# A change to a kernel

A Trainium2 kernel in raw Bass. Each change is traced through the code before it is run; then its result is given, and at the end why.

## The inputs

From the reference program:

~~~python
D_MODEL = 1024
BATCH = 1
SEQ = 512
DEPTH = 2
DEC_BATCH = 8
DEC_SEQ = 8
PAST_LEN = 4096
PAGE_SIZE = 128
N_A_LAYERS = (DEPTH + 1) // 2
N_C_LAYERS = DEPTH // 2
POOL_WINDOWS = (2, 4, 8, 16)
POOL_GROUPS = len(POOL_WINDOWS)
POOL_WIDTH = D_MODEL // 2
POOL_GW = POOL_WIDTH // POOL_GROUPS
POOL_BUF = max(POOL_WINDOWS) - 1
MLSTM_HEADS = 4
MLSTM_WIDTH = D_MODEL // 2
MLSTM_HD = MLSTM_WIDTH // MLSTM_HEADS
MLSTM_CHUNK = 64
CONV_W = 4
MIX_A = POOL_WIDTH + MLSTM_WIDTH
IN_A = 2 * POOL_WIDTH + 5 * MLSTM_WIDTH + 2 * MLSTM_HEADS
NSA_HEADS = 16
NSA_HD = D_MODEL // NSA_HEADS
NSA_KV = 4
NSA_REP = NSA_HEADS // NSA_KV
NSA_WIDTH = NSA_HEADS * NSA_HD
KVW = NSA_KV * NSA_HD
IN_C = NSA_WIDTH + 6 * KVW + 3 * NSA_HEADS + NSA_WIDTH
CMP_STRIDE = 16
CMP_BLOCK = 2 * CMP_STRIDE
SEL_BLOCK = 64
SEL_TOP = 16
WINDOW = 512
ROPE_THETA = 500000.0
ROPE_DIM = NSA_HD // 4
Q_BLOCK = 16
NEG = -1e30
FORCE = 1e4
EPS = 1e-6
kernel_name = "hybrid_pool_mlstm_nsa_decode_step"
~~~

The reference program's inputs, by name, type and shape:

~~~text
x_prompt: float32 [1, 512, 1024]
x_sample: float32 [8, 8, 1024]
c_prompt: float32 [1, 1024]
c_sample: float32 [8, 1024]
state_pool: float32 [1, 8, 15, 512]
state_conv: float32 [1, 8, 3, 1024]
state_C: float32 [1, 8, 4, 128, 128]
state_n: float32 [1, 8, 4, 128]
state_m: float32 [1, 8, 4]
cache_cmp_k: float32 [1, 320, 128, 4, 64]
cache_cmp_v: float32 [1, 320, 128, 4, 64]
cache_sel_k: float32 [1, 320, 128, 4, 64]
cache_sel_v: float32 [1, 320, 128, 4, 64]
cache_win_k: float32 [1, 8, 512, 4, 64]
cache_win_v: float32 [1, 8, 512, 4, 64]
page_table: int32 [8, 32]
a_norm: float32 [1, 1024]
a_ada_w: float32 [1, 1024, 3072]
a_ada_b: float32 [1, 3072]
a_w_in: float32 [1, 1024, 3592]
a_b_if: float32 [1, 8]
a_pool_w: float32 [1, 4, 128, 128]
a_pool_scale: float32 [1, 512]
a_conv_w: float32 [1, 4, 1024]
a_conv_b: float32 [1, 1024]
a_head_norm: float32 [1, 512]
a_w_out: float32 [1, 1024, 1024]
c_norm: float32 [1, 1024]
c_ada_w: float32 [1, 1024, 3072]
c_ada_b: float32 [1, 3072]
c_w_in: float32 [1, 1024, 3632]
c_b_gate: float32 [1, 48]
c_cmp_k_pos: float32 [1, 32]
c_cmp_k_w1: float32 [1, 64, 64]
c_cmp_k_b1: float32 [1, 64]
c_cmp_k_w2: float32 [1, 64, 64]
c_cmp_v_pos: float32 [1, 32]
c_cmp_v_w1: float32 [1, 64, 64]
c_cmp_v_b1: float32 [1, 64]
c_cmp_v_w2: float32 [1, 64, 64]
c_w_out: float32 [1, 1024, 1024]
final_norm: float32 [1024]
~~~

## The kernel

This version passes the check below. Parts that the changes do not touch are left out, as marked.

~~~python
from contextlib import ExitStack
import numpy as np
import concourse.bass as bass
from concourse import mybir
F32 = mybir.dt.float32
I32 = mybir.dt.int32
ALU = mybir.AluOpType
ACT = mybir.ActivationFunctionType
AX = mybir.AxisListType
P = 128
D = 1024
KT = D // P
TP = 512
NB = 8
TS = 8
NS = NB * TS
NT = TP + NS
# ... lines 18 to 22 left out
R = 4
# ... lines 24 to 30 left out
NC_P = 32
NEG = -1e30
EPS = 1e-6
# ... lines 34 to 37 left out
CL = 3 + TP
CS = 3 + TS
RING = 3
CHUNK = 512
CONST = {}
def const_array():
    parts, at = [], 0
    def put(name, a):
        nonlocal at
        full = np.zeros((P, a.shape[1]), np.float32)
        full[:a.shape[0]] = a
        CONST[name] = (at, a.shape[1])
        parts.append(full)
        at += a.shape[1]
    i = np.arange(P)
    put("causal_keep", (i[:, None] <= i[None, :]).astype(float))
    s = np.arange(NS)
    put("block_keep", ((s[:, None] // TS == s[None, :] // TS) & (s[:, None] <= s[None, :])).astype(float))
    put("batch_rows", (s[:, None] // TS == np.arange(NB)[None, :]).astype(float))
    put("head_rows", np.repeat(np.eye(H), P, axis=1))
    seg = np.ones(NT)
    seg[0] = 0
    seg[TP::TS] = 0
# ... lines 61 to 67 stand in the diff
    def rope(pos):
        ang = pos.astype(np.float32)[None, :] * freq[:, None]
        c, sn = np.cos(ang.astype(np.float64)), np.sin(ang.astype(np.float64))
        n = pos.size
        cos, sin = np.ones((DH, n)), np.zeros((DH, n))
# ... lines 73 to 75 left out
    tok = np.concatenate([np.arange(TP), PAST + np.tile(np.arange(TS), NB)])
# ... lines 77 to 79 left out
    swap = np.zeros((P, P))
# ... lines 81 to 122 left out
    return np.concatenate(parts, axis=1).astype(np.float32)
SMALL = {}
def small_array(v):
    parts, at = [], 0
    def put(name, a):
        nonlocal at
        a = np.asarray(a).reshape(a.shape[0], -1)
        full = np.zeros((P, a.shape[1]), np.float32)
        full[:a.shape[0]] = a
        SMALL[name] = (at, a.shape[1])
        parts.append(full)
        at += a.shape[1]
# ... lines 135 to 159 left out
    return np.concatenate(parts, axis=1)
# ... lines 161 to 182 left out
W_ADA_A, W_QK, W_POOL, W_GATE, W_V, W_O, W_Z = (0, 1, 2, 3, 6, 7), 4, 8, 10, 12, 14, 16
W_ADA_C, W_OUT_A = (9, 11, 13, 15, 17, 18), 19
W_CC, W_KK, W_VV, W_Q, W_ZC, W_OUT_C, W_END = 21, 22, 23, 24, 26, 28, 30
# ... lines 186 to 199 left out
def build(nc, v):
    with ExitStack() as ctx:
        def sbuf(name, cols, dt=F32, parts=P):
# ... lines 203 to 209 stand in the diff
        wring_ = sbuf("wring", RING * KT * CHUNK)
        pages = sbuf("pages", NB * PAGES, I32, 2)
        AN = (nc.sbuf_bytes_remaining // 4) & ~63
# ... lines 213 to 218 stand in the diff
        modC = mods[:, 216:432].rearrange("p (k b) -> p k b", b=9)
        def sm(name):
            o, w = SMALL[name]
            return small[:, o:o + w]
        top = [0]
        def take(cols):
            o = top[0]
            top[0] += cols
            assert top[0] <= AN, (top[0], AN)
            return arena[:, o:o + cols]
        ada_a, ada_c = [(w, "A", n) for n, w in enumerate(W_ADA_A)], [(w, "A", n) for n, w in enumerate(W_ADA_C)]
        plan_a = ada_a[0:4] + [(W_QK + n // 4, "F", n) for n in range(8)] + ada_a[4:6]
# ... lines 231 to 234 left out
        plan_ao = [(W_OUT_A + n // 4, "F", n) for n in range(8)]
        plan_c = [(W_CC, "T", n) for n in range(5)] + [(W_KK, "F", n) for n in range(4)]
        plan_c += [(W_VV, "T", n) for n in range(5)] + [(W_Q + n // 4, "F", n) for n in range(8)]
        plan_c += [(W_ZC + n // 4, "F", n) for n in range(8)] + [(None, "N", n) for n in range(5)]
        plan_co = [(W_OUT_C + n // 4, "F", n) for n in range(8)]
        unit_end, u = {}, 0
        first_unit = {}
        for name, plan in (("a", plan_a), ("ao", plan_ao), ("c", plan_c), ("co", plan_co)):
            first_unit[name] = u
            for chunk, _, _ in plan:
                u += 1
                unit_end[chunk] = u
        proj_done, proj_evac = sem("proj_done"), sem("proj_evac")
        ada_parts = sem("ada_parts")
        w_ready = [sem(f"w_ready{i}") for i in range(RING)]
        sent = [0]
# ... lines 251 to 262 stand in the diff
                if parts_at[0] is None:
                    return
                n, out = parts_at[0]
# ... lines 266 to 272 stand in the diff
                u = first_unit[name] + i
                if chunk is not None and chunk not in seen:
                    seen.add(chunk)
                    pe.wait_ge(w_ready[chunk % RING], 16 * (chunk // RING + 1))
                if ready is not None:
                    ready(i, add_parts)
                if u >= 3:
# ... lines 280 to 285 stand in the diff
                                         start=(k < 4), stop=(k >= 4), skip_group_check=True)
                    last.then_inc(ada_main, 1)
                    add_parts()
                    parts_at[0] = (parts, samp)
                    parts += 1
                    if between is not None:
                        between(i)
                    continue
# ... lines 294 to 299 stand in the diff
                        if k == 2:
                            add_parts()
                elif kind == "T":
                    m = P if index < 4 else NS
                    for k in range(KT):
                        last = pe.matmul(main[0:m, :], moving[k][:, index * P:index * P + m], w[:, k, :],
# ... lines 306 to 308 left out
                elif name == "a":
# ... lines 310 to 314 left out
                    for k in range(KT):
                        last = pe.matmul(samp[0:H, 0:NS], narrow[:, k, H * index:H * index + H], moving[k][:, TP:NT],
                                         start=(k == 0), stop=(k == KT - 1))
                else:
                    m = P if index < 4 else NS
                    for k in range(KT):
                        last = pe.matmul(main[0:m, 0:48], moving[k][:, index * P:index * P + m], narrow[:, k, 8:56],
                                         start=(k == 0), stop=(k == KT - 1))
                last.then_inc(proj_done, 1)
                if between is not None:
                    between(i)
# ... lines 326 to 332 stand in the diff
        def ca(name, parts=P):
            o, w = CONST[name]
            return constA[0:parts, o:o + w]
        qk_ = take(KT * NT)
        qk = qk_.rearrange("p (k n) -> p k n", k=KT)
        yp = take(4 * NT).rearrange("p (k n) -> p k n", k=4)
        va = take(5 * H * 129).rearrange("p (t h e) -> p t h e", t=5, h=H)
        og = take(4 * NT).rearrange("p (k n) -> p k n", k=4)
        ig, fx = take(NT), take(NT)
        mark_a = top[0]
        csil32 = take(KT * 32).rearrange("p (k b) -> p k b", k=KT)
        adap = take(CHUNK)
# ... lines 345 to 351 stand in the diff
        ztmp = std
        pstage = take(4 * 9 * 15).rearrange("p (k b j) -> p k b j", k=4, b=9)
        cstage = take(KT * 9 * 3).rearrange("p (k b j) -> p k b j", k=KT, b=9)
# ... lines 355 to 359 left out
        class Norm:
            def __init__(self, name, mod, norm, h, sq, std, am):
                self.mod, self.norm, self.h, self.sq, self.std, self.am = mod, norm, h, sq, std, am
                self.squared, self.summed, self.rooted = sem(name + "_squared"), sem(name + "_summed"), sem(name + "_rooted")
                self.scaled, self.h_prompt, self.h_sample = sem(name + "_scaled"), sem(name + "_hp"), sem(name + "_hs")
        def norm_act(act, n):
            act.activation(n.sq, xT_[:, :], ACT.Square).then_inc(n.squared, 1)
            act.wait_ge(n.summed, 1)
            act.activation(n.std[:, 0:TP], ps[:, 6, :], ACT.Sqrt, scale=1.0 / D, bias=eps[:, 0:1])
            act.activation(n.std[:, TP:NT], ps[:, 7, 0:NS], ACT.Sqrt, scale=1.0 / D, bias=eps[:, 0:1]).then_inc(n.rooted, 1)
        def norm_act_prompt(act, n):
            act.wait_ge(n.scaled, 2)
            for k in range(KT):
                act.activation(n.h[:, k, 0:TP], n.h[:, k, 0:TP], ACT.Identity,
                               scale=n.am[:, k, 0:1], bias=n.mod[:, k, 0:1]).then_inc(n.h_prompt, 1)
        def norm_pe(pe, n):
            pe.wait_ge(n.squared, 1)
            sq = n.sq.rearrange("p (k n) -> p k n", k=KT)
            for k in range(KT):
                pe.matmul(ps[:, 6, :], ones, sq[:, k, 0:TP], start=(k == 0), stop=(k == KT - 1))
            for k in range(KT):
                last = pe.matmul(ps[:, 7, 0:NS], ones, sq[:, k, TP:NT], start=(k == 0), stop=(k == KT - 1))
            last.then_inc(n.summed, 1)
        def norm_dve(dve, n, mod_evac=0):
            dve.wait_ge(n.rooted, 1)
            dve.reciprocal(n.std, n.std)
            dve.drain()
            dve.tensor_tensor(n.h, xT, n.std.unsqueeze(1).to_broadcast([P, KT, NT]), ALU.mult).then_inc(n.scaled, 1)
            if mod_evac:
                dve.wait_ge(proj_evac, mod_evac)
            dve.scalar_tensor_tensor(out=n.am, in0=n.mod[:, 8:16, :], scalar=1.0,
                                     in1=n.norm.unsqueeze(2).to_broadcast([P, KT, 9]), op0=ALU.add, op1=ALU.mult).then_inc(n.scaled, 1)
            dve.drain()
            hs = n.h[:, :, TP:NT].rearrange("p k (b t) -> p k b t", b=NB)
            dve.tensor_tensor(hs, hs, n.am[:, :, 1:9].unsqueeze(3).to_broadcast([P, KT, NB, TS]), ALU.mult)
            dve.drain()
            dve.tensor_tensor(hs, hs, n.mod[:, 0:8, 1:9].unsqueeze(3).to_broadcast([P, KT, NB, TS]),
                              ALU.add).then_inc(n.h_sample, 1)
        nA = Norm("normA", modA, sm("a_norm"), hT, qk_, std, amod)
        csil_zero, csilu_done = sem("csil_zero"), sem("csilu_done")
        pads_done, conv_done, conv_free = sem("pads_done"), sem("conv_done"), sem("conv_free")
        pool_mm, gate_done = sem("pool_mm"), sem("gate_done")
        pool_in, pool_out, out_staged, outs = sem("pool_in"), sem("pool_out"), sem("out_staged"), sem("outs")
        n_outs = [0]
        def store(eng, dst, src):
            n_outs[0] += 16
            eng.dma_start(dst, src).then_inc(outs, 16)
# ... lines 407 to 418 stand in the diff
                send_weights(sp, W_OUT_A + 2)
                sp.wait_ge(out_staged, 2)
                store(sp, v["conv_out"], cstage)
                store(sp, v["pool_out"], pstage)
                sp.wait_ge(outs, n_outs[0])
            @block.gpsimd
# ... lines 425 to 432 stand in the diff
                    if i == 0:
                        pe.wait_ge(csilu_done, 1)
                    if i == 1:
# ... lines 436 to 442 stand in the diff
                    if plan_a[i] in mix_after:
                        g = mix_after.index(plan_a[i])
                        pe.wait_ge(pool_in, g + 1)
                        if g >= 1:
                            pe.wait_ge(pool_out, g)
                        d = dbuf[:, g % 2, :]
# ... lines 449 to 458 stand in the diff
                norm_act(act, nA)
                u0 = first_unit["a"]
# ... lines 461 to 466 left out
                def evac_ada(i, index, mod, bias):
# ... lines 468 to 470 left out
                    act.wait_ge(ada_main, n + 1)
                    act.activation(adap, main, ACT.Copy).then_inc(ada_parts, 1)
                    act.wait_ge(proj_done, u0 + i + 1)
                    for ct in range(4):
# ... lines 475 to 480 stand in the diff
                act.wait_ge(pads_done, 3)
                for i, (chunk, kind, index) in enumerate(plan_a):
                    if i < 4:
                        continue
                    if kind == "A":
                        ours = chunk in W_ADA_A
                        evac_ada(i, index, modA if ours else modC, sm("a_ada_b" if ours else "c_ada_b"))
                        conv_silu(i)
                        continue
# ... lines 490 to 514 left out
                    else:
                        row, bias = (ig, sm("b_i")) if index == 0 else (fx, sm("b_f"))
                        act.activation(row[0:H, 0:TP], main[0:H, :], ACT.Identity, bias=bias[0:H, :])
                        last = act.activation(row[0:H, TP:NT], samp[0:H, 0:NS], ACT.Identity, bias=bias[0:H, :])
                    last.then_inc(proj_evac, 1)
                    conv_silu(i)
# ... lines 521 to 528 stand in the diff
                cb = sm("conv_b")
                dve.tensor_copy(qkE[:, :, CL:].rearrange("p k (b j) -> p k b j", b=NB)[:, :, :, 0:3], conv0)
                dve.tensor_copy(xpE[:, :, PL:].rearrange("p k (b j) -> p k b j", b=NB)[:, :, :, 0:15], pool0)
                dve.wait_ge(pads_done, 3)
                def conv(i):
                    dve.wait_ge(proj_evac, u0 + pos_a[W_QK + i // 4, i] + 1)
# ... lines 535 to 537 left out
                    xp_ = qkE[:, i, 0:CL]
# ... lines 539 to 553 left out
                def pool(g):
                    w = POOL_W[g]
                    dve.wait_ge(proj_evac, u0 + pos_a[W_POOL, g] + 1)
# ... lines 557 to 559 left out
                    for n in range(g + 1):
# ... lines 561 to 563 left out
                        lo = 2 * step - 1
# ... lines 565 to 579 left out
                def pool_gate(g):
                    dve.wait_ge(pool_mm, g + 1)
                    dve.wait_ge(proj_evac, u0 + pos_a[W_GATE, g] + 1)
# ... lines 583 to 595 left out
                dve.tensor_copy(cstage[:, :, 1:9, :], qkE[:, :, CL:].rearrange("p k (b j) -> p k b j", b=NB)[:, :, :, TS:CS]).then_inc(out_staged, 1)
                dve.tensor_copy(pstage[:, :, 0, :], xpE[:, :, TP:PL])
                dve.tensor_copy(pstage[:, :, 1:9, :], xpE[:, :, PL:].rearrange("p k (b j) -> p k b j", b=NB)[:, :, :, TS:PS]).then_inc(out_staged, 1)
                for i in range(4):
                    dve.wait_ge(proj_evac, u0 + pos_a[W_Z, i] + 1)
                    dve.tensor_tensor(og[:, i, :], og[:, i, :], ztmp, ALU.mult).then_inc(gate_done, 1)
# ... lines 602 to 624 left out
        in_c, zeroed = sem("in_c"), sem("zeroed")
        pe_m, act_m, dve_m = sem("pe_mlstm"), sem("act_mlstm"), sem("dve_mlstm")
        hs4 = range(H)
        PE = Order(["stats"] + [("kt", h) for h in hs4] + [n for h in hs4 for n in
                   [("bc", h)] + [("s", h, i) for i in range(5)] + [("pv", h, i) for i in range(5)] + [("cp", h)]
                   + [("cs", h, i) for i in range(3)]] + [("ht", h) for h in hs4])
# ... lines 631 to 641 left out
        with nc.Block() as block:
            @block.sync
            def _(sp):
                sp.dma_start(caug[:, :, :, 0:HD].rearrange("p b h e -> p (b h) e"), v["state_C"]).then_inc(in_c, 16)
                sp.wait_ge(dve_m, DV["staged"])
                sp.wait_ge(act_m, AC[("cp", H - 1)])
                store(sp, v["C_s"], caug[:, :, :, 0:HD].rearrange("p b h e -> p (b h) e"))
                store(sp, v["C_p"], cst[:, :, 0:HD])
                store(sp, v["n_out"], nst)
                store(sp, v["m_out"], mst)
                sp.wait_ge(outs, n_outs[0])
            @block.gpsimd
            def _(pool):
                pool.memset(stat_in, 0.0)
                pool.memset(stats_, 1.0)
                pool.memset(hm_, 1.0)
                pool.memset(den, 1.0)
                pool.memset(qz, 0.0).then_inc(zeroed, 1)
            @block.tensor
            def _(pe):
# ... lines 662 to 672 left out
                for h in hs4:
# ... lines 674 to 679 left out
                    for st in range(5):
                        if h or st >= 2:
                            pe.wait_ge(dve_m, DV[("p", h, st - 2)] if st >= 2 else DV[("p", h - 1, 4)])
                        lo, hi = (st * P, TP) if st < 4 else (TP, NT)
# ... lines 684 to 724 left out
            def _(act):
# ... lines 726 to 728 left out
                act.activation(t0, t0, ACT.Ln, bias=ones[0:H, 0:1]).then_inc(act_m, AC.one("ln"))
# ... lines 730 to 748 left out
                act.activation(ssq, ssq, ACT.Sqrt, scale=1.0 / HD, bias=eps[:, 0:1]).then_inc(act_m, AC.one("root"))
            @block.vector
            def _(dve):
# ... lines 752 to 780 left out
                dve.tensor_copy(mst[:, 1:9], t1[:, TP + TS - 1:NT:TS]).then_inc(dve_m, DV.one("rows"))
# ... lines 782 to 799 left out
                def weights(h, st):
# ... lines 801 to 854 left out
                dve.tensor_reduce(ssq, sq3, AX.X, ALU.add).then_inc(dve_m, DV.one("squares"))
# ... lines 856 to 858 left out
                dve.tensor_tensor(hm3, hm3, ssq.unsqueeze(2).to_broadcast([P, 5 * H, HD]), ALU.mult).then_inc(dve_m, DV.one("hm"))
# ... lines 860 to 866 left out
        def residual(dve, name, mod, count):
            for i in range(count):
                main, samp = banks(name, i)
                dve.wait_ge(proj_done, first_unit[name] + i + 1)
                s8 = samp[:, TP - HT:HT].rearrange("p (b t) -> p b t", b=NB)
                xs8 = xT[:, i, TP:NT].rearrange("p (b t) -> p b t", b=NB)
                for out, lo, hi in ((main, 0, HT), (samp, HT, TP)):
                    dve.scalar_tensor_tensor(out=xT[:, i, lo:hi], in0=out[:, 0:hi - lo], scalar=mod[:, 16 + i, 0:1], in1=xT[:, i, lo:hi],
                                             op0=ALU.mult, op1=ALU.add)
# ... lines 876 to 892 stand in the diff
        vv_ = take(5 * 512)
        vv = vv_.rearrange("p (t c) -> p t c", t=5)
        zT = take(KT * NT).rearrange("p (k n) -> p k n", k=KT)
# ... lines 896 to 921 left out
        narrow = narrow_.rearrange("p (k c) -> p k c", k=KT)
# ... lines 923 to 933 left out
        hC = hC_.rearrange("p (k n) -> p k n", k=KT)
        stdC = take(NT)
        amC = take(KT * 9).rearrange("p (k b) -> p k b", k=KT)
        t2 = pooled_[:, 0:NT]
        def cc_(name, parts=P):
            o, w = CONST[name]
            return constC[0:parts, o - BASE_C:o - BASE_C + w]
# ... lines 941 to 947 stand in the diff
        rope_tile = [kk[:, n, :] for n in range(4)] + [qT[:, n, :] for n in range(8)]
        u0c = first_unit["c"]
        with nc.Block() as block:
            @block.sync
            def _(sp):
                sp.dma_start(constD, v["constD"]).then_inc(in_d, 16)
                sp.dma_start(constC, v["constC"]).then_inc(in_d, 16)
                sp.dma_start(ktmp_[:, 0:320], v["pool_masks"]).then_inc(in_d, 16)
                sp.dma_start(narrow_, v["narrow"]).then_inc(in_d, 16)
                send_weights(sp, W_OUT_C)
                sp.wait_ge(proj_evac, u0c + 5)
                store(sp, v["cc_p"], ccz)
                store(sp, v["cc_s"], cczs[0:NS, :])
                sp.wait_ge(proj_evac, u0c + 14)
# ... lines 962 to 966 left out
            @block.gpsimd
            def _(pool):
                pool.memset(gates_, 0.0)
                pool.memset(qblk, 0.0)
                pool.memset(w1b, 0.0)
# ... lines 972 to 981 stand in the diff
                        pe.wait_ge(proj_evac, u0c + i)
                        if n:
# ... lines 984 to 996 stand in the diff
                    m = P if index < 4 else NS
                    if chunk in (W_CC, W_VV):
                        out = vv[:, index, :] if chunk == W_VV else (ccz[:, index, :] if index < 4 else cczs)
                        last = act.activation(out[0:m, :], main[0:m, :], ACT.Copy)
                    elif chunk is None:
                        last = act.activation(gates[0:m, index, :], main[0:m, 0:48], ACT.Copy)
                    else:
                        z = chunk in (W_ZC, W_ZC + 1)
                        out = kk[:, index, :] if chunk == W_KK else (zT if z else qT)[:, index, :]
# ... lines 1006 to 1008 left out
                    last.then_inc(proj_evac, 1)
                act.wait_ge(gate_sum, 1)
# ... lines 1011 to 1017 stand in the diff
                    for lh in range(2):
                        dve.tensor_scalar(wpos[:, x, lh, :], cc_("sub_rows"), sm("pos" + name)[:, lh:lh + 1], None, ALU.mult)
                    dve.tensor_scalar(wpool[:, x, :], pool_lo, sm("pos" + name)[:, 0:1], None, ALU.mult)
                    dve.drain()
                    dve.scalar_tensor_tensor(out=wpool[:, x, :], in0=pool_hi, scalar=sm("pos" + name)[:, 1:2],
                                             in1=wpool[:, x, :], op0=ALU.mult, op1=ALU.add)
                    for g in range(2):
                        rows = slice(g * DH, g * DH + DH)
                        dve.tensor_copy(w1b[rows, x, rows], sm("w1" + name)[rows, :])
                        dve.tensor_copy(w2b[rows, x, rows], sm("w2" + name)[rows, :])
# ... lines 1028 to 1031 left out
                for n in range(12):
# ... lines 1033 to 1042 left out
                    dve.tensor_tensor(tile, tile, t2, ALU.add).then_inc(roped, 1)
# ... lines 1044 to 1052 left out
                dve.wait_ge(proj_evac, u0c + len(plan_c))
                dve.tensor_tensor(gates, gates, sm("b_gate").unsqueeze(1).to_broadcast([P, 5, 48]), ALU.add).then_inc(gate_sum, 1)
# ... lines 1055 to 1082 left out
        pe_p, act_p, dve_p = sem("pe_pcmp"), sem("act_pcmp"), sem("dve_pcmp")
# ... lines 1084 to 1086 left out
        with nc.Block() as block:
            @block.tensor
            def _(pe):
# ... lines 1090 to 1110 left out
            def _(act):
                act.wait_ge(pe_p, PE2["hidk"])
                compress_act_hidden(act, 0, NC_P, 1).then_inc(act_p, AC2.one("hk"))
                act.wait_ge(pe_p, PE2["hidv"])
                compress_act_hidden(act, 1, NC_P, 7).then_inc(act_p, AC2.one("hv"))
                act.wait_ge(pe_p, PE2["vc"])
                act.activation(vcP, ps[0:2 * NC_P, 5, 0:P], ACT.Copy).then_inc(act_p, AC2.one("vcs"))
            @block.vector
            def _(dve):
# ... lines 1120 to 1163 left out
        in_pm = sem("in_prompt_masks")
        pe_a, act_a, dve_a = sem("pe_attn"), sem("act_attn"), sem("dve_attn")
# ... lines 1166 to 1200 left out
        pe_c, act_c, dve_c = sem("pe_cmp"), sem("act_cmp"), sem("dve_cmp")
        cring_slots = [spare[:, 0:SLOT], spare[:, SLOT:2 * SLOT], ccz_, constC[:, 0:SLOT]]
        cring = [slot.rearrange("p (q c) -> p q c", q=GP) for slot in cring_slots]
        c_in = [[sem(f"c_in_{eng}{s}") for s in range(CR)] for eng in ("sp", "pool")]
# ... lines 1205 to 1324 left out
        def prompt_max(dve, i):
# ... lines 1326 to 1329 left out
            for h in range(2):
                dve.tensor_tensor_reduce(Pb[:, b, h, 0:(t + 1) * P], ps[:, SB + h, 0:(t + 1) * P], causal4[:, (3 - t) * P:TP],
                                         -1.0, 3.0e38, ALU.add, ALU.min, negm[:, b, h:h + 1]).then_inc(dve_a, DV3.one(("m", i, h)))
# ... lines 1333 to 1343 left out
        def prompt_cmp_mask(dve, gp):
            dve.wait_ge(pe_a, PE3["sc%d" % gp])
            add = pcmp_add.rearrange("p (t n) -> p t n", t=4).unsqueeze(1).to_broadcast([P, R, 4, NC_P])
# ... lines 1347 to 1349 left out
            last.then_inc(dve_a, DV3.one("ca%d" % gp))
# ... lines 1351 to 1372 left out
        def prompt_gate(dve, u):
            last_step = max(i for i in ends_unit if ends_unit[i] == u)
            dve.wait_ge(pe_a, PE3[("pv", last_step)])
            dve.tensor_tensor(zT[:, u, 0:TP], ps[:, OB, :], zT[:, u, 0:TP], ALU.mult).then_inc(dve_a, DV3.one(("o", u)))
# ... lines 1377 to 1522 left out
        def dve_keys(dve, n, swapped_weights):
            x = ps[:, XB, 0:2 * NCMP].rearrange("p (c n) -> p c n", c=2)
            turn = cd("cmp_sin" if swapped_weights else "cmp_cos").unsqueeze(1).to_broadcast([P, 2, NCMP])
            if swapped_weights:
# ... lines 1527 to 1529 left out
                dve.tensor_tensor(kcT[:, :, 0:NCMP], kcT[:, :, 0:NCMP], ktmp[:, :, 0:NCMP], ALU.add).then_inc(dve_c, DC_.one(("kcb", n)))
# ... lines 1531 to 1552 left out
        def dve_select(dve, n):
            dve.wait_ge(pe_c, PC_["imp", n])
            dve.tensor_tensor(score, ps[:, XB, 192:192 + NSEL], cd("force"), ALU.add).then_inc(dve_c, DC_.one(("imp", n)))
# ... lines 1556 to 1593 left out
        kv_in = [[sem(f"kv_in_{eng}{s}") for s in range(KS)] for eng in ("sp", "pool")]
# ... lines 1595 to 1599 left out
        win_out = sem("win_out")
        pe_s, act_s, dve_s = sem("pe_sel"), sem("act_sel"), sem("dve_sel")
# ... lines 1602 to 1688 left out
        def pe_values(pe, n, at):
# ... lines 1690 to 1694 left out
            def add(x, m, at_row, values, start, stop):
# ... lines 1696 to 1730 left out
        def dve_scores(dve, n, i):
            bank = ps[:, 2 + i % 2, :]
            dve.wait_ge(pe_s, at4(PS_, n, ("s", i)))
            if i < NG:
                keep = drop_all[:, n, 8 * i:8 * i + 8].unsqueeze(2).to_broadcast([P, 8, 64])
                dve.tensor_tensor_reduce(SS[:, i * TP:i * TP + TP].rearrange("p (k n) -> p k n", k=8), bank.rearrange("p (k n) -> p k n", k=8),
                                         keep, -1.0, 3.0e38, ALU.add, ALU.min, mxs[:, i:i + 1]).then_inc(dve_s, DS_.one(("ev", i)))
# ... lines 1738 to 1740 left out
            else:
                dve.scalar_tensor_tensor(out=SS[:, SNEW:SNEW + NS], in0=bank[:, 0:NS], scalar=drop_all[:, n, NSEL - 1:NSEL],
                                         in1=new3[:, n, :], op0=ALU.add, op1=ALU.add)
                dve.tensor_tensor(SS[:, SWNEW:SWNEW + NS], bank[:, NS:2 * NS], new3[:, n, :], ALU.add).then_inc(dve_s, DS_.one(("ev", i)))
# ... lines 1745 to 1770 left out
        with nc.Block() as block:
            @block.sync
            def _(sp):
                sp.dma_start(pmask, v["prompt_masks"]).then_inc(in_pm, 16)
                for pair in range(NB * NG // 2):
                    load_cmp(sp, 0, pair)
                for n in range(NB):
                    for pair in range(NG // 2):
                        load_kv(sp, 0, n, pair)
                    load_window(sp, n)
            @block.gpsimd
            def _(pool):
                for pair in range(NB * NG // 2):
                    load_cmp(pool, 1, pair)
                for n in range(NB):
                    for pair in range(NG // 2):
                        load_kv(pool, 1, n, pair)
                        if n and pair == 1:
                            store_window(pool, n - 1)
                store_window(pool, NB - 1)
                pool.wait_ge(win_out, 32 * NB)
            @block.tensor
            def _(pe):
# ... lines 1794 to 1814 left out
            def _(act):
# ... lines 1816 to 1836 left out
            def _(dve):
# ... lines 1838 to 1859 left out
        so_turned, so_gated = sem("so_turned"), sem("so_gated")
        with nc.Block() as block:
            @block.tensor
            def _(pe):
                for b in range(NB):
                    pe.transpose(ps[:, b, 0:P], oS[:, b, :], ident).then_inc(so_turned, 1)
            @block.vector
            def _(dve):
                for b in range(NB):
                    dve.wait_ge(so_turned, b + 1)
                    for g2 in range(2):
                        rows = slice(g2 * DH, g2 * DH + DH)
                        got = ps[rows, b, 0:P].rearrange("p (c h t r) -> p c h r t", c=2, h=2, t=TS)[:, :, g2]
                        z = zT[rows, :, TP + b * TS:TP + b * TS + TS].rearrange("p (c r) t -> p c r t", c=2)
                        last = dve.tensor_tensor(z, got, z, ALU.mult)
                    last.then_inc(so_gated, 1)
# ... lines 1876 to 1878 left out
        f_sq, f_sum, f_root, f_out = sem("f_squared"), sem("f_summed"), sem("f_rooted"), sem("f_out")
        with nc.Block() as block:
            @block.sync
            def _(sp):
                send_weights(sp, W_END)
                sp.wait_ge(f_out, 2)
                store(sp, v["y"].rearrange("p (k n) -> p k n", k=KT)[:, 0:4], sqf.rearrange("p (k n) -> p k n", k=KT)[:, 0:4])
                store(sp, v["y"].rearrange("p (k n) -> p k n", k=KT)[:, 4:8], sqf.rearrange("p (k n) -> p k n", k=KT)[:, 4:8])
                sp.wait_ge(outs, n_outs[0])
            @block.tensor
            def _(pe):
                project(pe, "co", plan_co, [zT[:, k, :] for k in range(KT)], None)
                pe.wait_ge(f_sq, KT)
                sq = sqf.rearrange("p (k n) -> p k n", k=KT)
                for k in range(KT):
                    pe.matmul(ps[:, 6, :], ones, sq[:, k, 0:TP], start=(k == 0), stop=(k == KT - 1))
                for k in range(KT):
                    last = pe.matmul(ps[:, 7, 0:NS], ones, sq[:, k, TP:NT], start=(k == 0), stop=(k == KT - 1))
                last.then_inc(f_sum, 1)
            @block.scalar
            def _(act):
                for k in range(KT):
                    act.wait_ge(proj_evac, first_unit["co"] + k + 1)
                    act.activation(sqf[:, k * NT:k * NT + NT], xT[:, k, :], ACT.Square).then_inc(f_sq, 1)
                act.wait_ge(f_sum, 1)
                act.activation(stdF[:, 0:TP], ps[:, 6, :], ACT.Sqrt, scale=1.0 / D, bias=eps[:, 0:1])
                act.activation(stdF[:, TP:NT], ps[:, 7, 0:NS], ACT.Sqrt, scale=1.0 / D, bias=eps[:, 0:1]).then_inc(f_root, 1)
            @block.vector
            def _(dve):
                residual(dve, "co", modC, 8)
                dve.drain()
                dve.wait_ge(f_root, 1)
                dve.reciprocal(stdF, stdF)
                dve.drain()
                sq = sqf.rearrange("p (k n) -> p k n", k=KT)
                for k in range(KT):
                    last = dve.scalar_tensor_tensor(out=sq[:, k], in0=xT[:, k], scalar=sm("final_norm")[:, k:k + 1], in1=stdF,
                                                    op0=ALU.mult, op1=ALU.mult)
                    if k % 4 == 3:
                        last.then_inc(f_out, 1)
# ... lines 1919 to 1923 left out
def cmp_pages(v):
    return np.concatenate([v[f"cache_cmp_{x}"][0].reshape(-1, P, KVW) for x in "kv"], axis=2)
def kernel(**inputs):
    import concourse.bacc as bacc
    from concourse.bass_utils import run_bass_kernel_spmd
    v = {k: np.ascontiguousarray(np.asarray(a)) for k, a in inputs.items()}
    const = const_array()
    cut = CONST["tok_cos"][0]
# ... lines 1932 to 1938 stand in the diff
        "pool_masks": const[:, CONST["third part"]:CONST["fourth part"]],
        "prompt_masks": const[:, CONST["fourth part"]:],
        "x": tokens.T.reshape(KT, P, NT).transpose(1, 0, 2).reshape(P, -1),
        "narrow": narrow_weights(v).reshape(P, -1),
        "pool_w": v["a_pool_w"][0].transpose(1, 0, 2).reshape(P, -1),
        "weights": weight_chunks(v),
        "page_table": np.concatenate([by_queue(v["page_table"]),
                                      by_queue(v["page_table"].reshape(NB, 2, 4, 4).transpose(0, 1, 3, 2))], axis=0),
        "cmp_pages": cmp_pages(v),
        "kv_pages": np.concatenate([feature_pages(v["cache_sel_k"][0]), v["cache_sel_v"][0].reshape(-1, P, KVW)], axis=2),
        "win_kv": np.concatenate([feature_pages(v["cache_win_k"][0]),
                                  v["cache_win_v"][0].reshape(NB, 4, P, KVW).transpose(0, 2, 1, 3).reshape(NB, P, 4 * KVW)],
                                 axis=2),
# ... lines 1952 to 1986 left out
    return tuple(np.ascontiguousarray(a) for a in res)
~~~

## The check

Each version is built for the chip and then run in the instruction-level simulator with its race detector on. The run must end, and the outputs must be finite and agree with the reference within bounds. A version can fail by a data race, a semaphore race, a deadlock, NaN or inf, wrong values, a read of memory that it has not written, or a refusal by the build. The simulator fills memory that was never written with NaN and refuses most reads of bytes that still belong to an earlier tile.

## Change 1, to the kernel above

~~~diff
--- before.py
+++ after.py
@@ -61,7 +61,6 @@
     put("seg_keep", np.tile(seg, (H, 1)))
     put("seg_cut", np.tile(np.where(seg == 0, NEG, 0.0), (H, 1)))
     cnt = np.minimum(np.arange(16)[None, :] + 1, np.array(POOL_W)[:, None])
-    put("ada_sum", (i[:, None] % 32 == np.arange(1 + NB)[None, :]).astype(float))
     put("first_counts", np.tile((1.0 / cnt).reshape(1, -1), (P, 1)))
     half = DH // 8
     freq = np.power(np.float32(500000.0), -2.0 * np.arange(half, dtype=np.float32) / 16).astype(np.float32)
@@ -203,7 +202,7 @@
             return ctx.enter_context(nc.sbuf_tensor(name, [parts, cols], dt))
         def sem(name):
             return ctx.enter_context(nc.semaphore(name))
-        fixed = sbuf("fixed", 2 * P + 1)
+        fixed = sbuf("fixed", 2 * P + 1 + 1 + NB)
         small = sbuf("small", v["small"].shape[1])
         xT_ = sbuf("xT", KT * NT)
         mods = sbuf("mods", 2 * 24 * 9)
@@ -213,6 +212,7 @@
         arena = sbuf("arena", AN)
         ps = ctx.enter_context(nc.psum_tensor("ps", [P, 8, 512], F32))
         ident, ones, eps = fixed[:, 0:P], fixed[:, P:2 * P], fixed[:, 2 * P:2 * P + 1]
+        ada_sum = fixed[:, 2 * P + 1:]
         xT = xT_[:, :].rearrange("p (k n) -> p k n", k=KT)
         wring = wring_[:, :].rearrange("p (s k c) -> p s k c", s=RING, k=KT)
         modA = mods[:, 0:216].rearrange("p (k b) -> p k b", b=9)
@@ -251,12 +251,12 @@
         def send_weights(sp, upto):
             while sent[0] < min(upto, W_END):
                 n = sent[0]
-                if n >= RING:
+                if n > RING:
                     sp.wait_ge(proj_done, unit_end[n - RING])
-                sp.dma_start(wring_[:, (n % RING) * KT * CHUNK:(n % RING + 1) * KT * CHUNK],
-                             v["weights"][n]).then_inc(w_ready[n % RING], 16)
+                home = qkE_[:, 0:KT * CHUNK] if n == RING else wring_[:, (n % RING) * KT * CHUNK:(n % RING + 1) * KT * CHUNK]
+                sp.dma_start(home, v["weights"][n]).then_inc(w_ready[n % RING], 16)
                 sent[0] += 1
-        def project(pe, name, plan, moving, narrow, between=None, ready=None):
+        def project(pe, name, plan, moving, narrow, between=None, ready=None, each_k=None):
             seen = set()
             parts_at = [None]
             def add_parts():
@@ -266,7 +266,7 @@
                 parts_at[0] = None
                 pe.wait_ge(ada_parts, n + 1)
                 for ct in range(4):
-                    last = pe.matmul(out[:, 9 * ct:9 * ct + 9], adap[:, ct * P:ct * P + P], ca("ada_sum"), start=True, stop=True)
+                    last = pe.matmul(out[:, 9 * ct:9 * ct + 9], adap[:, ct * P:ct * P + P], ada_sum, start=True, stop=True)
                 last.then_inc(proj_done, 1)
             parts = 0
             for i, (chunk, kind, index) in enumerate(plan):
@@ -280,6 +280,8 @@
                     pe.wait_ge(proj_evac, u - 2)
                 main, samp = ps[:, 2 * (u % 3), :], ps[:, 2 * (u % 3) + 1, :]
                 w = wring[:, chunk % RING] if chunk is not None else None
+                if chunk == RING:
+                    w = qkE_[:, 0:KT * CHUNK].rearrange("p (k c) -> p k c", k=KT)
                 if kind == "A":
                     for k in range(KT):
                         last = pe.matmul(main[32 * (k % 4):32 * (k % 4) + 32, :], csil32[:, k, :], w[:, k, :],
@@ -294,6 +296,8 @@
                 if kind == "F":
                     ct = index % 4
                     for k in range(KT):
+                        if each_k is not None:
+                            each_k(i, k)
                         for half, out in ((0, main), (1, samp)):
                             last = pe.matmul(out[:, 0:HT], w[:, k, ct * P:ct * P + P], moving[k][:, half * HT:half * HT + HT],
                                              start=(k == 0), stop=(k == KT - 1))
@@ -326,7 +330,8 @@
         def banks(name, i):
             u = first_unit[name] + i
             return ps[:, 2 * (u % 3), :], ps[:, 2 * (u % 3) + 1, :]
-        in_small, in_x, in_n = sem("in_small"), sem("in_x"), sem("in_n")
+        in_small, in_x, in_n, in_consts = sem("in_small"), sem("in_x"), sem("in_n"), sem("in_consts")
+        in_first = sem("in_first")
         constA = take(v["constA"].shape[1])
         narrow_ = take(KT * 56)
         narrow = narrow_.rearrange("p (k c) -> p k c", k=KT)
@@ -345,7 +350,8 @@
         ada_main = sem("ada_main")
         h_ = take(KT * NT)
         hT = h_.rearrange("p (k n) -> p k n", k=KT)
-        qkE = take(KT * (CL + NB * CS)).rearrange("p (k n) -> p k n", k=KT)
+        qkE_ = take(KT * (CL + NB * CS))
+        qkE = qkE_.rearrange("p (k n) -> p k n", k=KT)
         xpE = take(4 * (PL + NB * PS)).rearrange("p (k n) -> p k n", k=4)
         cv = take(2 * NT).rearrange("p (s n) -> p s n", s=2)
         std = take(NT)
@@ -407,12 +413,14 @@
         with nc.Block() as block:
             @block.sync
             def _(sp):
-                sp.dma_start(small[:, :], v["small"]).then_inc(in_small, 16)
-                sp.dma_start(fixed[:, :], v["fixed"]).then_inc(in_small, 16)
+                nc_ = SMALL["c"][1]
+                sp.dma_start(small[:, 0:nc_], v["small"][:, 0:nc_]).then_inc(in_first, 16)
+                sp.dma_start(fixed[:, :], v["fixed"]).then_inc(in_first, 16)
                 sp.dma_start(xT_[:, :], v["x"]).then_inc(in_x, 16)
                 send_weights(sp, 1)
-                sp.dma_start(constA[:, :], v["constA"]).then_inc(in_small, 16)
-                send_weights(sp, 3)
+                sp.dma_start(small[:, nc_:], v["small"][:, nc_:]).then_inc(in_small, 16)
+                send_weights(sp, 4)
+                sp.dma_start(constA[:, :], v["constA"]).then_inc(in_consts, 16)
                 sp.dma_start(narrow_, v["narrow"]).then_inc(in_n, 16)
                 sp.dma_start(poolw_, v["pool_w"]).then_inc(in_n, 16)
                 sp.dma_start(pages[:, :], v["page_table"]).then_inc(in_n, 16)
@@ -425,8 +433,9 @@
             def _(pool):
                 pool.memset(csil32, 0.0).then_inc(csil_zero, 1)
                 pool.memset(va, 1.0).then_inc(pads_done, 1)
+                pool.memset(xpE[:, :, 0:15], 0.0).then_inc(pads_done, 1)
+                pool.wait_ge(ada_main, 4)
                 pool.memset(qkE[:, :, 0:3], 0.0).then_inc(pads_done, 1)
-                pool.memset(xpE[:, :, 0:15], 0.0).then_inc(pads_done, 1)
             @block.tensor
             def _(pe):
                 def ready(i, add_parts):
@@ -436,7 +445,6 @@
                         norm_pe(pe, nA)
                     if i == 4:
                         add_parts()
-                        pe.wait_ge(nA.h_prompt, KT)
                         pe.wait_ge(nA.h_sample, 1)
                         pe.wait_ge(in_n, 48)
                 def pool_mix(i):
@@ -449,10 +457,11 @@
                         pe.matmul(ps[:, 6, :], poolw[:, g, :], d[:, 0:TP], start=True, stop=True)
                         pe.matmul(ps[:, 7, 0:NS], poolw[:, g, :], d[:, TP:NT], start=True, stop=True).then_inc(pool_mm, 1)
                 mix_after = [(W_GATE, "F", 1), (W_GATE, "F", 2), (W_GATE, "F", 3), (W_V, "T", 0)]
-                project(pe, "a", plan_a, [hT[:, k, :] for k in range(KT)], narrow, ready=ready, between=pool_mix)
+                project(pe, "a", plan_a, [hT[:, k, :] for k in range(KT)], narrow, ready=ready, between=pool_mix,
+                        each_k=lambda i, k: pe.wait_ge(nA.h_prompt, k + 1) if i == 4 else None)
             @block.scalar
             def _(act):
-                act.wait_ge(in_small, 48)
+                act.wait_ge(in_first, 32)
                 act.wait_ge(csil_zero, 1)
                 act.activation(csil32[:, :, 0:9], sm("c").rearrange("p (k b) -> p k b", k=KT), ACT.Silu).then_inc(csilu_done, 1)
                 act.wait_ge(in_x, 16)
@@ -475,6 +484,7 @@
                         k = 4 * index + ct
                         last = act.activation(mod[:, k, :], samp[:, 9 * ct:9 * ct + 9], ACT.Identity, bias=bias[:, k:k + 1])
                     last.then_inc(proj_evac, 1)
+                act.wait_ge(in_small, 16)
                 for i in range(4):
                     evac_ada(i, i, modA, sm("a_ada_b"))
                 norm_act_prompt(act, nA)
@@ -521,8 +531,9 @@
             @block.vector
             def _(dve):
                 u0 = first_unit["a"]
-                dve.wait_ge(in_small, 48)
+                dve.wait_ge(in_small, 16)
                 norm_dve(dve, nA, mod_evac=4)
+                dve.wait_ge(in_consts, 16)
                 conv0 = sm("conv0").rearrange("p (k b j) -> p k b j", k=KT, b=NB)
                 pool0 = sm("pool0").rearrange("p (k b j) -> p k b j", k=4, b=NB)
                 cw = sm("conv_w").rearrange("p (k j) -> p k j", k=KT)
@@ -876,17 +887,6 @@
                 dve.tensor_tensor(s8, s8, mod[:, 16 + i, 1:9].unsqueeze(2).to_broadcast([P, NB, TS]), ALU.mult)
                 dve.drain()
                 dve.tensor_tensor(xs8, xs8, s8, ALU.add).then_inc(proj_evac, 1)
-        with nc.Block() as block:
-            @block.sync
-            def _(sp):
-                send_weights(sp, W_OUT_A + 2 + RING)
-            @block.tensor
-            def _(pe):
-                mv = [yp[:, k, :] for k in range(4)] + [og[:, k, :] for k in range(4)]
-                project(pe, "ao", plan_ao, mv, narrow)
-            @block.vector
-            def _(dve):
-                residual(dve, "ao", modA, 8)
         top[0] = 0
         BASE_D = CONST["second part"]
         constD = take(v["constD"].shape[1])
@@ -941,7 +941,35 @@
         def cd(name, parts=P):
             o, w = CONST[name]
             return constD[0:parts, o - BASE_D:o - BASE_D + w]
-        nC = Norm("normC", modC, sm("c_norm"), hC, zT.rearrange("p k n -> p (k n)"), stdC, amC)
+        nC = Norm("normC", modC, sm("c_norm"), hC, None, stdC, amC)
+        sqC = arena[:, AN - KT * NT:].rearrange("p (k n) -> p k n", k=KT)
+        with nc.Block() as block:
+            @block.sync
+            def _(sp):
+                send_weights(sp, W_OUT_A + 2 + RING)
+            @block.tensor
+            def _(pe):
+                mv = [yp[:, k, :] for k in range(4)] + [og[:, k, :] for k in range(4)]
+                def square_sum(k):
+                    pe.wait_ge(nC.squared, k + 1)
+                    pe.matmul(ps[:, 6, :], ones, sqC[:, k, 0:TP], start=(k == 0), stop=(k == KT - 1))
+                    last = pe.matmul(ps[:, 7, 0:NS], ones, sqC[:, k, TP:NT], start=(k == 0), stop=(k == KT - 1))
+                    if k == KT - 1:
+                        last.then_inc(nC.summed, 1)
+                project(pe, "ao", plan_ao, mv, narrow, between=lambda i: square_sum(i - 1) if i else None)
+                square_sum(KT - 1)
+            @block.scalar
+            def _(act):
+                for k in range(KT):
+                    act.wait_ge(proj_evac, first_unit["ao"] + k + 1)
+                    act.activation(sqC[:, k, :], xT[:, k, :], ACT.Square).then_inc(nC.squared, 1)
+                act.wait_ge(nC.summed, 1)
+                for lo, hi in ((0, P), (P, TP)):
+                    act.activation(stdC[:, lo:hi], ps[:, 6, lo:hi], ACT.Sqrt, scale=1.0 / D, bias=eps[:, 0:1]).then_inc(nC.rooted, 1)
+                act.activation(stdC[:, TP:NT], ps[:, 7, 0:NS], ACT.Sqrt, scale=1.0 / D, bias=eps[:, 0:1]).then_inc(nC.rooted, 1)
+            @block.vector
+            def _(dve):
+                residual(dve, "ao", modA, 8)
         in_d, swapped, roped, set_up = sem("in_d"), sem("swapped"), sem("roped"), sem("set_up")
         gate_sum, gate_sig, qblk_done = sem("gate_sum"), sem("gate_sig"), sem("qblk_done")
         rope_unit = [5, 6, 7, 8] + list(range(14, 22))
@@ -972,10 +1000,13 @@
                 pool.memset(w2b, 0.0).then_inc(set_up, 1)
             @block.tensor
             def _(pe):
-                norm_pe(pe, nC)
-                pe.wait_ge(nC.h_prompt, KT)
-                pe.wait_ge(nC.h_sample, 1)
-                pe.wait_ge(in_d, 64)
+                def ready(i):
+                    if i < 4:
+                        pe.wait_ge(nC.h_prompt, i + 1)
+                    if i == 4:
+                        pe.wait_ge(nC.h_sample, 1)
+                    if i == 5:
+                        pe.wait_ge(in_d, 64)
                 def swap(i):
                     if i - 1 in rope_unit:
                         n = rope_unit.index(i - 1)
@@ -984,13 +1015,16 @@
                             pe.wait_ge(roped, n)
                         pe.matmul(ps[:, 6, :], cc_("swap"), rope_tile[n][:, 0:TP], start=True, stop=True)
                         pe.matmul(ps[:, 7, 0:NS], cc_("swap"), rope_tile[n][:, TP:NT], start=True, stop=True).then_inc(swapped, 1)
-                project(pe, "c", plan_c, [hC[:, k, :] for k in range(KT)], narrow, between=swap)
+                project(pe, "c", plan_c, [hC[:, k, :] for k in range(KT)], narrow, between=swap, ready=lambda i, _: ready(i))
             @block.scalar
             def _(act):
-                norm_act(act, nC)
-                norm_act_prompt(act, nC)
+                for t in range(4):
+                    act.wait_ge(nC.scaled, t + 1)
+                    for k in range(KT):
+                        h = nC.h[:, k, t * P:t * P + P]
+                        last = act.activation(h, h, ACT.Identity, scale=nC.am[:, k, 0:1], bias=nC.mod[:, k, 0:1])
+                    last.then_inc(nC.h_prompt, 1)
                 act.wait_ge(set_up, 1)
-                act.wait_ge(nC.summed, 1)
                 for i, (chunk, kind, index) in enumerate(plan_c):
                     main, samp = banks("c", i)
                     act.wait_ge(proj_done, u0c + i + 1)
@@ -1011,7 +1045,23 @@
                 act.activation(gates_, gates_, ACT.Sigmoid).then_inc(gate_sig, 1)
             @block.vector
             def _(dve):
-                norm_dve(dve, nC)
+                dve.scalar_tensor_tensor(out=nC.am, in0=nC.mod[:, 8:16, :], scalar=1.0,
+                                         in1=nC.norm.unsqueeze(2).to_broadcast([P, KT, 9]), op0=ALU.add, op1=ALU.mult)
+                dve.wait_ge(nC.rooted, 3)
+                for lo, hi in ((0, P), (P, 2 * P), (TP, NT), (2 * P, 3 * P), (3 * P, TP)):
+                    dve.reciprocal(stdC[:, lo:hi], stdC[:, lo:hi])
+                    dve.drain()
+                    last = dve.tensor_tensor(nC.h[:, :, lo:hi], xT[:, :, lo:hi], stdC[:, lo:hi].unsqueeze(1).to_broadcast([P, KT, hi - lo]),
+                                             ALU.mult)
+                    if hi <= TP:
+                        last.then_inc(nC.scaled, 1)
+                        continue
+                    hs = nC.h[:, :, TP:NT].rearrange("p k (b t) -> p k b t", b=NB)
+                    dve.drain()
+                    dve.tensor_tensor(hs, hs, nC.am[:, :, 1:9].unsqueeze(3).to_broadcast([P, KT, NB, TS]), ALU.mult)
+                    dve.drain()
+                    dve.tensor_tensor(hs, hs, nC.mod[:, 0:8, 1:9].unsqueeze(3).to_broadcast([P, KT, NB, TS]),
+                                      ALU.add).then_inc(nC.h_sample, 1)
                 dve.wait_ge(in_d, 64)
                 dve.wait_ge(set_up, 1)
                 for x, name in enumerate("kv"):
@@ -1932,7 +1982,8 @@
     tokens = np.concatenate([v["x_prompt"][0], v["x_sample"].reshape(NS, D)], axis=0)
     arrays = {
         "small": small_array(v),
-        "fixed": np.concatenate([np.eye(P), np.ones((P, P)), np.full((P, 1), EPS)], axis=1).astype(np.float32),
+        "fixed": np.concatenate([np.eye(P), np.ones((P, P)), np.full((P, 1), EPS),
+                                 np.arange(P)[:, None] % 32 == np.arange(1 + NB)[None, :]], axis=1).astype(np.float32),
         "constA": const[:, :cut],
         "constC": const[:, cut:CONST["second part"]],
         "constD": const[:, CONST["second part"]:CONST["third part"]],
~~~

### Trace

1. Hunks in order.
- `ada_sum` leaves `const_array`; `fixed` grows from 257 to 266 columns and holds it.
- `send_weights`: chunk 3 gets home `qkE_[:, 0:4096]`, and the wait test becomes `n > RING`. Semaphores `w_ready[0..2]`, `proj_done`.
- `project`: new `each_k`, the `ada_sum` operand, and `w` for chunk 3 read from `qkE_`.
- New semaphores `in_consts`, `in_first`; `qkE_` is named.
- Sync loads: `small` split in two, four weight chunks sent early, `constA` later.
- Pool: the `qkE` pad memset is moved behind `ada_main >= 4`.
- PE, ACT and DVE waits in block A.
- Block "ao" is moved after the C layout; it gains squares in `sqC`, sums in banks 6 and 7, and roots in `stdC`.
- Block C: PE `ready`, ACT in four token slices, DVE in five slices.
- Host array `fixed`.

2. `ada_sum`. Host: eye 128, ones 128, EPS 1, mask 9 = 266 columns, matching `2 * P + 1 + 1 + NB`. The view `fixed[:, 257:]` is [128, 9], as the old constant was. PE reads it after `csilu_done`, which ACT raises only after `in_first >= 32`. Both DMAs on `in_first` add up to 32, so that wait needs both in full. Closed.

3. Split of `small`. `nc_ = SMALL["c"][1]` takes the first columns, so "c" must start at column 0. The `put` calls are left out, and nothing printed contradicts it. ACT reads `c` after `in_first`; `a_ada_b` is read after `in_small >= 16`, whose only DMA is now the second part. DVE reads `a_norm` after `in_small`. `eps` and `ones` lie in `fixed`. DVE's constants from `constA` follow `in_consts >= 16`, again one DMA.

4. Chunk 3's home, memory side. `qkE_` has 8 * (515 + 8 * 11) = 8 * 603 = 4824 columns, so 4096 fit. PE reads it at i = 3, kind "A". Who else writes these bytes?
- Pool's pad memset waits `ada_main >= 4`, raised by the last main matmul of i = 3.
- DVE's `qkE[:, :, CL:]` copy stands before `pads_done`, but follows `norm_dve(..., mod_evac=4)`, which waits for `proj_evac >= 4`; that evacuation needs `proj_done >= 4`, after chunk 3's matmuls.
- ACT's projections into `qkE` follow `pads_done >= 3`, and exactly three increments exist.

The bytes are ordered.

5. Chunk 3's home, semaphore side. `then_inc(w_ready[n % RING], 16)` gives n = 3 the semaphore `w_ready[0]`, shared with n = 0. Trips on SP:
- `send_weights(sp, 1)`: n = 0, no wait, `w_ready[0] += 16`.
- The second part of `small`, no wait.
- `send_weights(sp, 4)`: n = 1 on `w_ready[1]`, n = 2 on `w_ready[2]`, n = 3 on `w_ready[0]`. The test `n > RING` is 3 > 3, false, so no wait.

Before the change the test was `n >= RING`, so n = 3 waited for `proj_done >= unit_end[0] = 1`, which comes after PE's own `wait_ge(w_ready[0], 16)`. At that time only chunk 0 could supply the 16.

6. What does PE wait for? At i = 0, chunk 0: `pe.wait_ge(w_ready[chunk % RING], 16 * (0 + 1))`, that is `w_ready[0] >= 16`. Now chunks 0 and 3 may both be in flight, adding up to 32 to it. Could queue order on SP save it? The Trainium skill's DMA page says a DMA's 16 is made of single increments by engines that finish independently, that completion is not FIFO per issuing engine, and that two in-flight DMAs on one semaphore let the first wait pass before the first DMA has landed. For example, 15 increments of chunk 0 and 1 of chunk 3 make 16 while one engine's share of `wring` slot 0 is absent.

Is something else holding chunk 3 back? Between the two issues SP executes no `wait_ge`. PE's other gate at i = 0 is `csilu_done`, dependent on `in_first`, which orders neither weight DMA. So the wait for 16 can be met by different increments, and this is a finding. The later wait for chunk 3, `>= 32`, needs both in full and is sound.

7. Later chunks. n = 4 waits for `unit_end[1]` = 2, so PE has passed `w_ready[1] >= 16`. n = 6 reuses slot 0 and `w_ready[0]`, but waits for `unit_end[3]` = 4, after PE's wait of 32. The fault is limited to the pair 0 and 3.

8. Block A `each_k`. At i = 4, kind "F", k = 0 waits `h_prompt >= 1`, and k = 7 waits 8. ACT raises it once per k. Half 1 also reads sample columns, covered by `h_sample` in `ready`. `add_parts()` is called before these waits, so the fourth evacuation that `norm_dve` needs can finish. No cycle.

9. Block "ao". ACT waits `proj_evac` up to k + 1 and squares `xT[:, k]`; the increment is on the last DVE write of that k, after drains. PE after unit i runs `square_sum(i - 1)`, which needs only the residual of unit i - 1. Unit 1 needs `squared >= 1`; the tail needs 8. No cycle. Banks 6 and 7 are outside the projection's 0 to 5. `rooted` gets 2 + 1 = 3 and DVE waits for 3 in the next block. `stdC` is written after `summed`, hence after every read of `yp`, `og` and `sqC` by PE, whose matmuls complete in program order. `sqC` holds the last 4608 columns of the arena, while `yp` and `og` are taken near its start; the exact AN is not formable from the printed lines.

10. Block C. DVE raises `scaled` for the four slices with hi <= 512; ACT waits 1 to 4 and raises `h_prompt` once per slice. `am` is followed by a drain before the first `scaled`. Does the sample slice leave ACT stuck? It needs nothing from ACT. PE at i = 0 to 3 waits 1 to 4 and reads its own 128 columns; i = 4 waits `h_sample`; i = 5 reads all, and waits `in_d >= 64` before the first swap. ACT starts evacuating only after all four slices, yet PE can reach unit 3 meanwhile. DVE and ACT touch disjoint slices. Closed.

11. Weighing. The reworked norms and the borrowed `qkE_` hold. The fault first met is PE's first weight wait, `w_ready[0] >= 16`, which chunk 3's unguarded increments can also satisfy. It comes from the issue structure and not from timing, so a detector of ambiguous waits should report it at the first projection. The possible stale read of slot 0 is a consequence of the same wait. The forecast is a semaphore race; the doubt left is whether the detector treats same-queue DMA increments as ordered.

Verdict before the run: it fails with a semaphore race (chance of passing: 20 in 100).

### Result

The version failed with a semaphore race.

~~~text
SemaphoreRace: PE (I-112) waits for semaphore $103 w_ready0 >= 16, which can be met by SP (I-55) (incremented it to 16) and also by SP (I-59) (incremented it to 32): on hardware the wait may pass after either.
~~~

## Trying a fix

Steps 5 and 6 found this fault. PE's `w_ready0 >= 16` for chunk 0 counts either SP I-55 or I-59, chunks 0 and 3. A repair can separate their increments without delaying chunk 3; a semaphore of its own does so, and later slot-0 counts then drop by 16.

~~~diff
--- before.py
+++ after.py
@@ -247,5 +247,5 @@
         proj_done, proj_evac = sem("proj_done"), sem("proj_evac")
         ada_parts = sem("ada_parts")
-        w_ready = [sem(f"w_ready{i}") for i in range(RING)]
+        w_ready = [sem(f"w_ready{i}") for i in range(RING + 1)]
         sent = [0]
         def send_weights(sp, upto):
@@ -255,5 +255,5 @@
                     sp.wait_ge(proj_done, unit_end[n - RING])
                 home = qkE_[:, 0:KT * CHUNK] if n == RING else wring_[:, (n % RING) * KT * CHUNK:(n % RING + 1) * KT * CHUNK]
-                sp.dma_start(home, v["weights"][n]).then_inc(w_ready[n % RING], 16)
+                sp.dma_start(home, v["weights"][n]).then_inc(w_ready[RING if n == RING else n % RING], 16)
                 sent[0] += 1
         def project(pe, name, plan, moving, narrow, between=None, ready=None, each_k=None):
@@ -274,5 +274,9 @@
                 if chunk is not None and chunk not in seen:
                     seen.add(chunk)
-                    pe.wait_ge(w_ready[chunk % RING], 16 * (chunk // RING + 1))
+                    if chunk == RING:
+                        pe.wait_ge(w_ready[RING], 16)
+                    else:
+                        loads = chunk // RING + 1 - int(chunk > RING and chunk % RING == 0)
+                        pe.wait_ge(w_ready[chunk % RING], 16 * loads)
                 if ready is not None:
                     ready(i, add_parts)
~~~

Chunk 0 alone now raises `w_ready[0]` to 16, and chunk 3 raises `w_ready[3]` to 16. Chunk 6 brings `w_ready[0]` to 32 and chunk 9 to 48, as `loads` expects; chunk 6 is issued only after `proj_done >= 4`. The new risks are a miscount, which would deadlock, and one more semaphore. A fault in the reworked C norm, whose arena layout is partly left out, could still have been hidden. Chance of passing: 84 in 100.

The patched version passed the check.

The run confirms that this patch clears the reported race and that no further fault shows; it was not run on a chip. The patch cures the fault: chunk 3 is still issued without a wait, and nothing of the change is given up. The forecast says of a miscount "which would deadlock"; that holds for a count too high, while one too low would let PE pass before its chunk had landed.

## Why change 1 failed

A wait for at least a count is sound when an increment that it did not count is ordered after the wait, or after the increments that it counted. Chunk 3's were ordered after neither. Before the change, `if n >= RING` held chunk 3 until `proj_done` reached 1, which PE raises only after passing its own wait for chunk 0.

The Trainium skill's DMA page gives the reason on hardware: two DMAs in flight on one semaphore can fill the first one's count before its data has landed. A chip could therefore multiply with stale bytes in `wring` slot 0; that harm was not run here.

The trace in hindsight. The forecast before the first run was right, and by the right cause. Steps 5 and 6 decide the case, and both hold. Step 3 rested on left-out lines for "c" starting at column 0, and step 9 left the arena size unformed. The result settles step 11's doubt: the detector does not take the increments of two DMAs of the same SP queue as ordered by the queue alone. The patched version keeps the borrowed `qkE_` home, the split loads and the reworked norms and passes, so the simulator found no fault in the memory order argued in steps 4 and 8 to 10.

To carry over. When a prefetch is made deeper by borrowing an extra buffer, check the completion semaphore as well as the bytes: if it is still chosen modulo the old ring size, removing the reuse wait can put two DMAs in flight on one semaphore, unless something else orders the second after the first has landed or after the wait for it.
